# A change to a kernel

A Trainium2 kernel in raw Bass. Each change is traced through the code before it is run; then its result is given, and at the end why.

## The inputs

From the reference program:

~~~python
D_MODEL = 1024
BATCH = 1
SEQ = 128
DEPTH = 2
DEC_BATCH = 1
DEC_SEQ = 512
PAST_LEN = 128
GRID_W = 64
N_MIXERS = 2
N_MLA_LAYERS = (DEPTH + 1) // 2
N_NAT_LAYERS = DEPTH // 2
MLA_HEADS = 16
MLA_NOPE_DIM = 64
MLA_ROPE_DIM = 32
MLA_V_DIM = 64
MLA_Q_LORA = 384
MLA_KV_LORA = 256
MLA_IN_DIM = MLA_Q_LORA + MLA_KV_LORA + MLA_ROPE_DIM
MLA_SCALE = (MLA_NOPE_DIM + MLA_ROPE_DIM) ** -0.5
ROPE_THETA = 10000.0
NAT_HEADS = 16
NAT_HEAD_DIM = D_MODEL // NAT_HEADS
NAT_SCALE = NAT_HEAD_DIM ** -0.5
WIN_H = 8
WIN_W = 16
Q_COLS = WIN_W
K_COLS = 2 * WIN_W
N_COL_BLOCKS = GRID_W // Q_COLS
N_EXPERTS = 16
N_GROUPS = 4
EXPERTS_PER_GROUP = N_EXPERTS // N_GROUPS
TOPK_GROUPS = 1
TOP_K = 2
D_EXPERT = 256
Q_BLOCK = 128
NORM_EPS = 1e-6
NEG_INF = -1e30
kernel_name = 'hybrid_mla_natten_grouped_moe_diffusion_step'
~~~

The reference program's inputs, by name, type and shape:

~~~text
x_prompt: float32 [1, 128, 1024]
x_sample: float32 [1, 512, 1024]
cache_mla_ckv: float32 [1, 1, 128, 256]
cache_mla_krope: float32 [1, 1, 128, 32]
cache_nat_k: float32 [1, 1, 128, 16, 64]
cache_nat_v: float32 [1, 1, 128, 16, 64]
c: float32 [1, 1024]
c_ctx: float32 [1024]
w_ada: float32 [2, 1024, 6144]
b_ada: float32 [2, 6144]
norm_mix: float32 [2, 1024]
norm_ffn: float32 [2, 1024]
norm_final: float32 [1024]
mla_w_in: float32 [1, 1024, 672]
mla_q_norm: float32 [1, 384]
mla_w_uq: float32 [1, 384, 1536]
mla_kv_norm: float32 [1, 256]
mla_w_ukv: float32 [1, 256, 2048]
mla_w_o: float32 [1, 1024, 1024]
nat_w_qkv: float32 [1, 1024, 3072]
nat_rpb: float32 [1, 16, 15, 31]
nat_w_o: float32 [1, 1024, 1024]
w_router: float32 [1024, 16]
router_bias: float32 [16]
moe_w_gate: float32 [2, 16, 1024, 256]
moe_w_up: float32 [2, 16, 1024, 256]
moe_w_down: float32 [2, 16, 256, 1024]
~~~

## The kernel

This version passes the check below. Parts that the changes do not touch are left out, as marked.

~~~python
from contextlib import ExitStack
import numpy as np
import concourse.bass as bass
from concourse import mybir
F32 = mybir.dt.float32
I32 = mybir.dt.int32
U32 = mybir.dt.uint32
ALU = mybir.AluOpType
ACT = mybir.ActivationFunctionType
AXX = mybir.AxisListType.X
P = 128
D = 1024
KD = D // P
NT = 5
CTX = 4
TOK = NT * P
DEPTH = 2
# ... lines 18 to 21 left out
QL, KVL = 384, 256
# ... lines 23 to 25 left out
E, G4, DE = 16, 4, 256
EPS = 1e-6
NEG = -1e30
# ... lines 29 to 41 left out
C_ID, C_TRI, C_ONE = 0, 128, 256
# ... lines 43 to 52 left out
C_FREE = 1078
# ... lines 54 to 61 stand in the diff
    c[:, C_ID:C_ID + P] = np.eye(P)
    c[:, C_TRI:C_TRI + P] = p[:, None] < p[None, :]
    c[:, C_ONE:C_ONE + P] = 1.0
    qc, kc = p // ROWS, np.arange(LOCAL) // ROWS
# ... lines 66 to 68 left out
        at = C_MASK + n * LOCAL
# ... lines 70 to 91 left out
    k[:, K_IOTA:K_IOTA + P] = np.arange(1, P + 1)
    k[:, K_LT:K_LT + E * E] = (np.arange(E)[None, :] < np.arange(E)[:, None]).reshape(-1)
# ... lines 94 to 99 stand in the diff
        def sem(name):
            return ctx.enter_context(nc.semaphore(name))
        def sb(name, n, parts=P, dt=F32):
            return ctx.enter_context(nc.sbuf_tensor(name, [parts, n], dt))
        const = sb("const", NCONST)
        X = sb("resid", NT * D)
        W = sb("weights", 3 * 4096)
        HT = sb("ht", KD * TOK)
        R = sb("rows", 6 * D)
        BIG = sb("big", 20480)
# ... lines 110 to 114 left out
        latG = sb("latG", QL + KVL)
        st = sb("stats", 160)
        rt = sb("route", 1340 + 96)
        rti = sb("slot_of", 6 * NT, P, U32)
        rtx = sb("tiles", 40, 1, I32)
        wrt = sb("wrouter", KD * E)
        info = sb("info", 30)
        rbias = rt[:, 1420:1436]
        PS = ctx.enter_context(nc.psum_tensor("PS", [P, 8 * 512], F32))
        mod = modT[:, :].rearrange("p (x c k) -> p x c k", x=2, c=2)
        ident = const[:, C_ID:C_ID + P]
        ones = const[:, C_ONE:C_ONE + 1].to_broadcast([P, P])
        tri = const[:, C_TRI:C_TRI + P]
        def x_(t):
            return X[:, t * D:(t + 1) * D]
        def row(i):
            return R[:, i * D:(i + 1) * D]
# ... lines 132 to 136 left out
        def big(off, n, k=None):
            assert off + n <= 20480
            v = BIG[:, off:off + n]
            return v if k is None else v.rearrange("p (k n) -> p k n", k=k)
        def bank(b, n=512, at=0):
            return PS[:, b * 512 + at:b * 512 + at + n]
        hT = HT[:, :].rearrange("p (k t) -> p k t", k=KD)
        OT = hT
        HB = [big(7296 + i * D, D) for i in range(NT)]
        HM = [big(5120 + i * D, D) for i in range(NT)]
        tmpw = [big(13824 + i * 512, 512) for i in range(2)]
# ... lines 148 to 167 left out
        kcT = big(19456, 1024, KD)
        biasb = [R[:, i * 1152:(i + 1) * 1152].rearrange("p (v k) -> p v k", v=3) for i in range(4)]
# ... lines 170 to 179 stand in the diff
        moved_tok = big(1552, 13)
# ... lines 181 to 189 left out
        lgT = [big(7040 + i * P, P) for i in range(2)]
# ... lines 191 to 193 left out
        zero = big(3400, D)
        rk = big(0, NK)
# ... lines 196 to 201 stand in the diff
        gfin = HT[:, 4096:4096 + D]
        at_token = big(2304, NT * P)
        def part_at(l, t):
            at = (0, 2, 4, 6, (6, 0)[l])[t] * 512
            return PS[:, at:at + D]
        modD = nc.dram_tensor("modrows", [DEPTH, 2, 6 * D], F32).ap()
        toepD = nc.dram_tensor("toeplitz", [H, 2 * ROWS, TLEN], F32).ap()
        hD, xD = ([nc.dram_tensor(f"{n}rows{l}", [TOK + 2 * P, D], F32).ap() for l in range(DEPTH)] for n in "hx")
        s_const, s_x, s_vec, s_par, s_ck = (sem(n) for n in ("const_in", "x_in", "vec_in", "gains_and_router_in", "mlacache_in"))
# ... lines 211 to 215 left out
        n_sd, n_rs, n_ha, n_hd, n_tr, n_ta, n_td = (sem(f"norm_{n}") for n in (
            "sqrt", "rstd", "scaled", "h_dve", "transposed", "hT_act", "hT_dve"))
        n_st = sem("norm_stored")
        STORED = ("f0", "f1", "fin")
        def stored(norm):
            return 16 * NT * (2, 4, 5)[STORED.index(norm)]
        def upto(norm, tiles):
# ... lines 223 to 228 stand in the diff
            return STORED.index(norm) * NT + tiles
        x_rdy = sem("x_ready")
        r_ab = sem("rows_in")
        r_g = sem("gates_in")
        m_acc = sem("ada_sums_on_dve")
        m_mm, m_b, m_cp, m_st, m_tr, m_md = (sem(f"ada_{n}") for n in ("products", "bias_in", "rows", "stored", "transposed", "columns"))
        w_in = [sem(f"w_in{i}") for i in range(5)]
        w_half = sem("w_in3_second_half")
        g_mm, g_ea, g_ed = (sem(f"products_{x}") for x in ("done", "taken_act", "taken_dve"))
        AT_MM = {"win": 0, "uq": 10, "wo0": 42, "vproj": 52, "wo1": 62}
        AT_EA = {"win": 0, "uq": 5, "vproj": 21}
        AT_ED = {"win": 0, "uq": 5, "wo0": 21, "vproj": 31, "wo1": 32}
# ... lines 241 to 254 left out
        b_in = [sem(f"bias_in{i}") for i in range(4)]
        b_ok = sem("bias_masked")
        qk_mm, qk_ea = sem("qkT_done"), sem("qkT_act")
        kc_in, kc_tr, kc_ta = sem("natcache_in"), sem("kc_ko_transposed"), sem("kcT_kout_act")
# ... lines 259 to 265 stand in the diff
        e_gw, e_dw, e_gi, e_ys = ([[sem(f"moe{l}_{n}{i}") for i in range(2)] for l in range(DEPTH)] for n in (
            "gateup_in", "down_in", "rows_in", "y_stored"))
        e_tab, e_next = ([sem(f"moe{l}_{n}") for l in range(DEPTH)] for n in ("tables_ready", "last_tiles_moved"))
        c_in = [sem(f"x_back{t}") for t in range(NT)]
        e_sel = sem("last_slots_in_token_order")
        c_part, c_sum = sem("last_rows_in_token_order"), sem("x_summed")
        (e_tr, e_ta, e_td, e_gu, e_sg, e_ga, e_ac, e_at, e_ae, e_dn, e_gr, e_yd) = (
            [sem(f"moe{l}_{n}") for l in range(DEPTH)] for n in (
                "rowsT", "rowsT_act", "rowsT_dve", "gateup", "sigmoid", "silu", "acts", "actsT", "actsT_sbuf",
                "down", "gate_rows", "y_rows"))
# ... lines 276 to 278 left out
        LOADS = [[("ada", 0, j) for j in FRONT] + [("win", 0, 0), ("win", 0, 1), ("uq", 0, 0), ("uq", 0, 1), ("ukv", 0, 0)]
# ... lines 280 to 282 left out
        SLOTS_ = [[0, 1, 2, 3, 0, 1, 2, 0, 2] + [0, 1] * 4 + [0, 1] + [2] * 4,
# ... lines 284 to 298 left out
        def w_rank(g, n):
            every = SLOTS_[0] + SLOTS_[1]
# ... lines 301 to 318 left out
        def last_in(slot, g, n):
            every = [(i, x) for y in range(2) for i, x in zip(SLOTS_[y], LOADS[y])]
# ... lines 321 to 337 left out
        def rinv_spread(l, w):
            at = 108 + 2 * (w % 2)
            dst = spread_rinv[l][:, w % 2 * P:(w % 2 + 1) * P].rearrange("p (x n) -> p x n", x=2)
# ... lines 341 to 345 left out
        def _(sp):
# ... lines 347 to 376 left out
            for l in range(DEPTH):
# ... lines 378 to 385 left out
                if l == 1:
                    for h in range(4, H, 2):
                        sp.wait_ge(a_mx, 2 * NW + 10 * (h // 2 - 1))
# ... lines 389 to 395 stand in the diff
                    load_gu(3)
# ... lines 397 to 451 left out
        def _(pool):
            chain = [0]
            def link(ins):
                chain[0] += 1
                ins.then_inc(s_pool, 1)
                pool.wait_ge(s_pool, chain[0])
# ... lines 458 to 506 left out
            def rotate(src, dst, t, nh):
                cs, sn = (const[:, c + 16 * t:c + 16 * t + 16].rearrange("p (x i) -> p x i", x=2).unsqueeze(1).to_broadcast([P, nh, 2, 8])
                          for c in (C_COS, C_SIN))
                tm = [ropet[:, n, 0:nh] for n in range(4)]
# ... lines 511 to 517 left out
            def halves(v, nh):
# ... lines 519 to 525 left out
            pool.nop().then_inc(l_qr, 1)
            pool.wait_ge(g_ea, AT_EA["uq"] + 10)
            pool.wait_ge(g_ed, AT_ED["uq"] + 10)
            for t in range(4):
                v = q[:, t, :].rearrange("p (h n) -> p h n", h=H)[:, :, NOPE:QD].rearrange("p h (x f i) -> p h x f i", x=2, f=2)
                link(rotate(v, v, t, H))
# ... lines 532 to 537 stand in the diff
                pool.dma_start(nvc, a["natv"]).then_inc(kc_in, 16)
# ... lines 539 to 541 left out
                def bias_masks(h):
                    pool.wait_ge(b_in[h % 4], 48 * (h // 4 + 1) + 16)
                    for n, v in enumerate((0, 2)):
                        mask = const[:, C_MASK + n * LOCAL:C_MASK + (n + 1) * LOCAL]
                        b = biasb[h % 4][:, v, P:]
# ... lines 547 to 552 stand in the diff
                for j in range(2):
                    pool.wait_ge(g_ea, AT_EA["vproj"] + 9)
                    pool.wait_ge(g_ed, AT_ED["vproj"] + 1)
                    cols = slice(j * 512, (j + 1) * 512)
# ... lines 557 to 559 left out
                pool.dma_start(o["v"], nv[:, CTX, :]).then_inc(s_out, 16)
                for h in range(H):
                    bias_masks(h)
            pay = rt[:, 1290:1310]
            for l in range(DEPTH):
                if l == 1:
                    attention_1()
# ... lines 567 to 582 stand in the diff
                rows_of(tok_at[:, 2:3], 0)
                def add_rows(token, par):
                    pool.indirect_dma_start(xD[l], bass.IndirectOffsetOnAxis(ap=token.bitcast(U32), axis=0),
# ... lines 586 to 628 left out
        def _(pe):
            def transpose(dst, src, n=P):
                return pe.transpose(dst, src, const[0:n, C_ID:C_ID + n])
# ... lines 632 to 661 left out
            def mod_transpose(i):
                pe.wait_ge(m_cp, i + 1)
                if col_rank(i) >= 2:
# ... lines 665 to 702 stand in the diff
                pe.wait_ge(rr_m, (NT + 1) * l + t + 2)
                if t >= 2:
                    pe.wait_ge(rr_hot, 7 * l + t)
# ... lines 706 to 721 stand in the diff
                    ins = pe.matmul(bank(6, 2 * TILES), place[:, n, :], paid[:, n], start=(n == 0), stop=(n == 2 * NT - 1))
                ins.then_inc(rr_cnt, 1)
            def first_rows(l, tiles, halves=(0, 1)):
# ... lines 725 to 734 stand in the diff
                for t in range(NT):
                    ins = pe.matmul(bank(6, 1), hot[1][:, t, :], pay2[:, t:t + 1], start=(t == 0), stop=(t == NT - 1))
                ins.then_inc(rr_cnt, 1)
# ... lines 738 to 922 left out
            def out_projection(l):
                name = f"wo{l}"
# ... lines 925 to 970 stand in the diff
                    pe.wait_ge(e_gi[l][par], gi)
                    for c in range(KD):
                        ins = transpose(bank(3, P, c * P), gat[par][:, c * P:(c + 1) * P])
                    ins.then_inc(e_tr[l], 1)
# ... lines 975 to 1151 left out
        def _(act):
            chain = [0]
            def link(ins):
                chain[0] += 1
                ins.then_inc(s_act, 1)
                act.wait_ge(s_act, chain[0])
            def rms(s, t):
# ... lines 1159 to 1161 left out
                act.activation(sd[:, t:t + 1], ss[:, t:t + 1], ACT.Sqrt, scale=1.0 / D, bias=const[:, C_EPS:C_EPS + 1]).then_inc(n_sd, 1)
            def warm(func):
                act.activation(st[:, 140:141], const[:, C_EPS:C_EPS + 1], func)
            def f_stage(l):
                s = f"f{l}"
                def store(t):
# ... lines 1168 to 1206 stand in the diff
                        act.wait_ge(c_sum, NT + t + 1)
                        rms("fin", t)
                    if t >= 2:
                        v = t - 2
                        act.wait_ge(n_ha, plain("fin", v + 1))
                        act.dma_start(o["y"][v * P:(v + 1) * P, :], HB[v]).then_inc(n_st, 16)
                act.wait_ge(n_st, stored("fin"))
# ... lines 1214 to 1332 left out
            def moe(l):
                def rows_T(ready, b=3):
                    act.wait_ge(e_tr[l], ready)
                    act.activation(gatT[:, 0:4, :], bank(b).rearrange("p (c n) -> p c n", c=4), ACT.Copy).then_inc(e_ta[l], 1)
                def sigmoid(ready, free):
                    act.wait_ge(e_gu[l], ready)
# ... lines 1339 to 1345 stand in the diff
                    rows_T(n + 2)
# ... lines 1347 to 1363 left out
            def v_out(u):
                act.wait_ge(g_mm, AT_MM["vproj"] + u + 1)
                t, j = WIN[u]
                act.activation(nv[:, t, j * 512:(j + 1) * 512], bank(4 + u % 2), ACT.Copy).then_inc(g_ea, 1)
            for t in range(NT + 1):
                if t < NT:
                    act.wait_ge(c_sum, t + 1)
# ... lines 1371 to 1377 stand in the diff
                    ins.then_inc(n_ta, 1)
# ... lines 1379 to 1383 left out
            act.activation(kcT[:, :, :], bank(0, D).rearrange("p (c n) -> p c n", c=KD), ACT.Copy).then_inc(kc_ta, 1)
            for n in range(16):
                act.wait_ge(qk_mm, n + 1)
                u = QK[n]
                dst = qT[:, u, :] if u < 8 else kT[:, u - 8, :]
# ... lines 1389 to 1412 left out
        def _(dve):
            chain = [0]
            def link(ins):
                chain[0] += 1
                ins.then_inc(s_dve, 1)
                dve.wait_ge(s_dve, chain[0])
            def tt(dst, x, y, op):
                return dve.tensor_tensor(dst, x, y, op)
            def rstd(s, t):
                i = NORMS.index(s)
                sd, rs = (st[:, n + 5 * i:n + 5 * i + 5] for n in (25, 50))
                dve.wait_ge(n_sd, upto(s, t + 1))
                dve.reciprocal(rs[:, t:t + 1], sd[:, t:t + 1]).then_inc(n_rs, 1)
            def norm_fin():
                i = NORMS.index("fin")
                rs = st[:, 50 + 5 * i:55 + 5 * i]
# ... lines 1429 to 1612 left out
            for w in range(NW + 2):
# ... lines 1614 to 1629 left out
                    o_out(0, w - 2)
# ... lines 1631 to 1640 stand in the diff
                    ins = dve.tensor_scalar(tok_at[:, r::2].bitcast(U32), toks[:, r:STAT:2], spare, 2048.0, ALU.min, ALU.add)
# ... lines 1642 to 1648 left out
            def f_stage(l):
                s = f"f{l}"
                i = NORMS.index(s)
# ... lines 1652 to 1670 stand in the diff
                    return dve.tensor_reduce(dst, src, AXX, op)
                def x_half(t, j):
                    u = 2 * t + j
                    dve.wait_ge(g_mm, AT_MM[f"wo{l}"] + u + 1)
# ... lines 1675 to 1782 stand in the diff
                w4 = wide.rearrange("p (e f) -> p e f", f=E)
                link(tt(w4, rk[:, K_LT:K_LT + E * E].rearrange("p (e f) -> p e f", f=E), ext.unsqueeze(1).to_broadcast([P, E, E]), ALU.mult))
# ... lines 1785 to 1790 stand in the diff
                link(tt(pos, pos, rank, ALU.add))
                link(tt(pos, pos, const[:, C_T128:C_T128 + E].unsqueeze(1).to_broadcast([P, NT, E]), ALU.add))
                for c in range(2):
                    link(tt(tm, oh[c], pos, ALU.mult))
                    link(reduce(sm[8 + c], tm, ALU.add))
# ... lines 1796 to 1821 left out
            def moe(l):
# ... lines 1823 to 1836 left out
                def gate_rows(token, first, second):
# ... lines 1838 to 1843 left out
                    dve.scalar_tensor_tensor(out=grow, in0=row(5), scalar=rs_[:, 121:122], in1=grow, op0=ALU.mult, op1=ALU.add).then_inc(e_gr[l], 1)
                def y_out(ready, gates, par, free):
                    dve.wait_ge(e_dn[l], ready)
                    dve.wait_ge(e_gr[l], gates)
                    if free is not None:
# ... lines 1849 to 1855 stand in the diff
# ... lines 1856 to 1900 left out
            for t in range(NT + 1):
                if t < NT - 1:
                    x_sum(0, t + 1)
                if t < NT:
                    rstd("m1", t)
                    dve.wait_ge(n_rs, upto("m1", t + 1))
                    at = 50 + 5 * NORMS.index("m1") + t
                    dve.tensor_scalar(HM[t], x_(t), st[:, at:at + 1], None, ALU.mult).then_inc(n_ha, 1)
                if t == NT:
# ... lines 1910 to 1916 stand in the diff
                    ins.then_inc(n_td, 1)
# ... lines 1918 to 1995 left out
    ins = {n[3:]: nc.dram_tensor(n, v.shape, F32, kind="ExternalInput").ap() for n, v in arrays.items()}
# ... lines 1997 to 2004 left out
~~~

## The check

Each version is built for the chip and then run in the instruction-level simulator with its race detector on. The run must end, and the outputs must be finite and agree with the reference within bounds. A version can fail by a data race, a semaphore race, a deadlock, NaN or inf, wrong values, a read of memory that it has not written, or a refusal by the build. The simulator fills memory that was never written with NaN and refuses most reads of bytes that still belong to an earlier tile.

## Change 1, to the kernel above

~~~diff
--- before.py
+++ after.py
@@ -54,8 +54,8 @@
 C_SEL = 300
 C_PICK = 286
 NCONST = 1083
-K_IOTA, K_LT, K_STEP, K_BASE, K_FIRST = 0, 128, 384, 388, 404
-NK = 420
+K_IOTA, K_LT, K_STEP, K_BASE, K_FIRST, K_TIE = 0, 128, 384, 388, 404, 420
+NK = 436
 def constants():
     c = np.zeros((P, NCONST + NK), np.float32)
     p = np.arange(P)
@@ -94,6 +94,7 @@
     k[:, K_STEP:K_STEP + 4] = np.arange(1, NT) * P
     k[:, K_BASE:K_BASE + E] = P * (E - 1) - first_tile
     k[:, K_FIRST:K_FIRST + E] = E - np.arange(E)
+    k[:, K_TIE:K_TIE + 16] = (np.arange(4)[None, :] < np.arange(4)[:, None]).reshape(-1)
     return c
 def build(nc, a, o):
     with ExitStack() as ctx:
@@ -170,10 +171,10 @@
         Pn = [[W[:, 4096 + (2 * i + j) * 384:4096 + (2 * i + j + 1) * 384] for j in range(2)] for i in range(3)]
         PTn = [W[:, 6400 + i * 896:6400 + (i + 1) * 896] for i in range(2)]
         gat = HB[0:2]
-        gatT = big(11776, D, KD)
-        sig = big(12800, DE)
-        actv = big(13056, DE)
-        actT = big(13312, DE, 2)
+        gatT = big(12416, D, KD)
+        sig = big(19712, DE)
+        actv = big(19968, DE)
+        actT = big(20224, DE, 2)
         yb = [big(13568 + i * D, D) for i in range(2)]
         grow = big(512, D)
         last_tok = big(1536, 15)
@@ -196,6 +197,9 @@
         hot = [big(at, NT * P).rearrange("p (t n) -> p t n", t=NT) for at in (512, 1152)]
         rs_ = big(1792, 128)
         pay2 = big(1920, NT)
+        f_rows, f_col = latG[0:32, 0:P], latG[:, 128:160].rearrange("p (c x k) -> p c x k", c=2, x=2)
+        wrf = latG[:, 160:416].rearrange("p (c k e) -> p c k e", c=2, e=E)
+        wsum, lbias = (latG[:, at:at + 2 * E].rearrange("p (c e) -> p c e", c=2) for at in (416, 448))
         upto_M = [rt[:, MZ:MZ + E]] + [big(6400 + t * E, E) for t in range(NT - 1)]
         GU = [big(2304, 4096), big(15616, 4096), W[:, 0:4096], W[:, 4096:8192], HT[:, 0:4096]]
         DN = [W[:, 8192:10240], W[:, 10240:12288], R[:, 0:2048], R[:, 2048:4096]]
@@ -223,6 +227,8 @@
             return NORMS.index(norm) * NT + tiles
         def hcol(norm, tiles):
             return upto(norm, tiles) + (3 if norm != "m0" else 0)
+        def turned(norm, halves):
+            return {"m0": 0, "f0": NT, "m1": 3 * NT, "f1": 4 * NT}[norm] + halves
         def plain(norm, tiles):
             return ("m0", "m1", "fin").index(norm) * NT + tiles
         def hrow(norm, tiles):
@@ -259,7 +265,8 @@
         ko_out = sem("kout_stored")
         vs_in = sem("v_shifted")
         rr_lt, rr_lc, rr_lg, rr_sg, rr_m, rr_cnt, rr_tot, rr_tab, rr_hot, rr_info = (sem(n) for n in (
-            "logitsT_parts", "logitsT_copied", "logits", "scores", "choice", "ranks", "choices_summed", "tile_table", "first_slots", "first_info"))
+            "logitsT_parts", "logitsT_copied", "logits", "scores", "choice", "ranks", "shift_logits_and_choices_summed", "tile_table", "first_slots", "first_info"))
+        rr_ls = sem("logits_scaled")
         u_in = [sem(f"expert_gateup_in{i}") for i in range(5)]
         d_in = [sem(f"expert_down_in{i}") for i in range(4)]
         DNS = (4, 4, 3, 3)
@@ -389,7 +396,7 @@
                         bias_in_head(h)
                         bias_in_head(h + 1)
                     sp.wait_ge(a_o, 2 * NW)
-                    sp.wait_ge(r_g, 32 * 3)
+                    sp.wait_ge(r_g, 96 + 64)
                     sp.wait_ge(r_ab, 80 * 2)
                     load_gu(0)
                     load_gu(1)
@@ -532,6 +539,12 @@
             pool.nop().then_inc(l_qr, 1)
             for i in range(4, 12):
                 mod_rows(i)
+            def router_in(l):
+                pool.wait_ge(m_st, 32 * 8 * (l + 1))
+                for c in range(2):
+                    at = ((l * 2 + c) * 48 + 24) * P
+                    pool.dma_start(latG[16 * c:16 * c + 16, 0:P], bass.AP(modD.tensor, at, [[P, 16], [1, P]])).then_inc(r_g, 16)
+            router_in(0)
             def attention_1():
                 pool.wait_ge(c_in[NT - 1], 16)
                 pool.dma_start(kcr, a["natk"]).then_inc(kc_in, 16)
@@ -547,6 +560,7 @@
                         pool.tensor_tensor(b, b, mask, ALU.add).then_inc(b_ok, 1)
                 for i in range(16, 24):
                     mod_rows(i)
+                router_in(1)
                 pool.wait_ge(kc_ta, 2)
                 pool.dma_start(o["k"], kout).then_inc(ko_out, 16)
                 pool.wait_ge(ko_out, 16)
@@ -567,16 +581,17 @@
                 s = f"f{l}"
                 pool.wait_ge(a_o, NW * (l + 1))
                 pool.wait_ge(m_st, 32 * 8 * (l + 1))
+                pool.wait_ge(r_g, 96 * l + 32)
                 gates_in(f"m{l}", l, 16)
                 rows_in(s, l, 24)
                 pool.dma_start(rk, a["const"][:, NCONST:]).then_inc(r_ab, 16)
-                pool.wait_ge(x_rdy, hrow(s, NT))
+                pool.wait_ge(x_rdy, 2 * hrow(s, NT))
                 gates_in(s, l, 40)
                 def rows_of(token, par):
                     pool.indirect_dma_start(gat[par], None, hD[l], bass.IndirectOffsetOnAxis(
                         ap=token.bitcast(U32), axis=0)).then_inc(e_gi[l][par], 16)
                 pool.wait_ge(n_st, stored(s))
-                pool.wait_ge(n_tr, upto(s, NT))
+                pool.wait_ge(n_tr, turned(s, 2 * NT))
                 pool.wait_ge(rr_info, 2 * l + 1)
                 rows_of(first_tok, 1)
                 pool.wait_ge(rr_info, 2 * l + 2)
@@ -665,38 +680,40 @@
                     pe.wait_ge(m_md, col_rank(i) - 1)
                 transpose(PS[:, mod_at(i):mod_at(i) + P], modrow[:, :]).then_inc(m_tr, 1)
             def x_transposes(s, t):
-                if s[0] == "f":
-                    pe.wait_ge(n_hd, 2 * hrow(s, t + 1) - 1)
-                else:
-                    pe.wait_ge(n_ha, plain(s, t + 1))
-                back = 1 if s[0] == "f" else 2
-                if t >= back:
-                    pe.wait_ge(n_ta, hcol(s, t + 1 - back))
-                    pe.wait_ge(n_td, hcol(s, t + 1 - back))
-                b = 0 if s[0] == "f" else 2 * (t % 2)
+                pe.wait_ge(n_ha, plain(s, t + 1))
+                if t >= 2:
+                    pe.wait_ge(n_ta, hcol(s, t - 1))
+                    pe.wait_ge(n_td, hcol(s, t - 1))
+                b = 2 * (t % 2)
                 for c in range(KD):
-                    if s[0] == "f" and c == 4:
-                        pe.wait_ge(n_hd, 2 * hrow(s, t + 1))
                     ins = transpose(bank(b, P, c * P), (HM if s == "m1" else HB)[t][:, c * P:(c + 1) * P])
+                ins.then_inc(n_tr, 1)
+            def row_transposes(l, t, j):
+                s = f"f{l}"
+                pe.wait_ge(x_rdy, 2 * hrow(s, t) + j + 1)
+                if t:
+                    pe.wait_ge(n_td if j else n_ta, hcol(s, t))
+                for c in range(4 * j, 4 * j + 4):
+                    ins = transpose(bank(0, P, c * P), x_(t)[:, c * P:(c + 1) * P])
                 ins.then_inc(n_tr, 1)
             def logit_parts(l, t):
                 s = f"f{l}"
                 pe.wait_ge(n_ta, hcol(s, t + 1))
                 pe.wait_ge(n_td, hcol(s, t + 1))
                 if t == 0:
-                    pe.wait_ge(s_par, 64)
+                    pe.wait_ge(rr_tot, 2 * l + 1)
                     pe.wait_ge(rr_m, (NT + 1) * l + 1)
                 at = 3 * 512 + t % 2 * P
                 for k in range(2):
                     for g in range(4):
                         n = 2 * g + k
-                        ins = pe.matmul(PS[32 * g:32 * g + E, at:at + P], wrt[:, n * E:(n + 1) * E], hT[:, n, t * P:(t + 1) * P],
+                        ins = pe.matmul(PS[32 * g:32 * g + E, at:at + P], wrf[:, t // CTX, n], hT[:, n, t * P:(t + 1) * P],
                                         start=(k == 0), stop=(k == 1))
                 ins.then_inc(rr_lt, 1)
             def logits(l, t):
                 pe.wait_ge(rr_lc, NT * l + t + 1)
                 if t:
-                    pe.wait_ge(rr_sg, NT * l + t)
+                    pe.wait_ge(rr_ls, NT * l + t)
                 pe.matmul(bank(6, E, t * E), lgT[t % 2], const[:, C_SEL:C_SEL + E], start=True, stop=True).then_inc(rr_lg, 1)
             M = [rt[:, MZ + t * E:MZ + (t + 1) * E] for t in range(NT)]
             def counts(l, t):
@@ -706,16 +723,17 @@
                 if 1 <= t < NT - 1:
                     pe.matmul(bank(7, E, t * E), ones, upto_M[t - 1], start=True, stop=False)
                 pe.matmul(bank(7, E, t * E), tri, M[t], start=(t == 0), stop=True).then_inc(rr_cnt, 1)
+            def router_columns(l):
+                pe.wait_ge(r_g, 96 * l + 32)
+                pe.transpose(bank(6, 32, 6 * E), f_rows, const[0:32, C_ID:C_ID + 32]).then_inc(rr_cnt, 1)
+            def shift_logits(l):
+                pe.wait_ge(rr_tot, 2 * l + 1)
+                pe.matmul(bank(6, 2 * E, 6 * E), ones, latG[:, 416:416 + 2 * E], start=True, stop=True).then_inc(rr_cnt, 1)
             def totals(l):
-                pe.wait_ge(rr_tot, l + 1)
+                pe.wait_ge(rr_tot, 2 * l + 2)
                 pe.matmul(bank(2, E, E), ones, upto_M[NT - 1], start=True, stop=True).then_inc(rr_cnt, 1)
             def sums_below(l):
                 pe.matmul(bank(7, E, (NT - 1) * E), ones, upto_M[NT - 2], start=True, stop=False)
-            def zeroed(l):
-                for b in range(2):
-                    pe.wait_ge(g_ed, AT_ED[f"wo{l}"] + 2 * NT - 1 + b)
-                    pe.matmul(bank(4 + b), ones, const[:, C_TRI:C_TRI + 1].to_broadcast([P, 512]), start=True, stop=False)
-                    first_rows(l, (0, 1), (b,))
             def tile_tables(l):
                 pe.wait_ge(rr_hot, 7 * l + 7)
                 for n in range(2 * NT):
@@ -725,10 +743,13 @@
                 for t in tiles:
                     pe.wait_ge(rr_hot, 7 * l + t + 1)
                     for b in halves:
+                        pe.wait_ge(n_hd, 2 * hrow(f"f{l}", t) + b + 1)
+                        if t == 0:
+                            pe.wait_ge(g_ed, AT_ED[f"wo{l}"] + 2 * NT - 1 + b)
                         for c in range(4):
                             k = 4 * b + c
                             ins = pe.matmul(bank(4 + b, P, c * P), HB[t][:, k * P:(k + 1) * P], hot[0][:, t, :],
-                                            start=False, stop=(t == NT - 1 and c == 3))
+                                            start=(t == 0 and c == 0), stop=(t == NT - 1 and c == 3))
                 return ins
             def first_tokens(l):
                 pe.wait_ge(rr_hot, 7 * l + 6)
@@ -925,46 +946,44 @@
                 s = f"f{l}"
                 w = [w_(w_wait(pe, name, 0, j), KD, 512) for j in range(2)]
                 pe.wait_ge(a_o, NW * (l + 1))
+                router_columns(l)
                 for t in range(NT):
                     for j in range(2):
                         u = 2 * t + j
                         if u >= 2:
                             pe.wait_ge(g_ed, AT_ED[name] + u - 1)
                         for k in range(KD):
-                            if u == 2 * NT - 2 and k == 4:
-                                x_transposes(s, t - 1)
-                            if u == 2 * NT - 1 and k == 2:
+                            if t and j == 0 and k == 4:
+                                row_transposes(l, t - 1, 0)
+                                row_transposes(l, t - 1, 1)
+                            if t and j == 1 and k == 2:
                                 logits(l, t - 1)
-                            if u == 2 * NT - 1 and k == 6:
+                            if t >= 2 and j == 1 and k == 6:
                                 counts(l, t - 2)
                             ins = pe.matmul(bank(4 + j), OT[:, k, t * P:(t + 1) * P], w[j][:, k, :], start=(k == 0), stop=(k == KD - 1))
                         ins.then_inc(g_mm, 1)
+                        if u == 0:
+                            shift_logits(l)
                         if j == 0 and t:
                             if l == 0:
                                 mod_transpose(11 + t)
-                            if t < NT - 1:
-                                x_transposes(s, t - 1)
-                            else:
-                                logit_parts(l, t - 1)
-                    if 1 <= t < NT - 1:
-                        logit_parts(l, t - 1)
-                    if 2 <= t < NT - 1:
-                        counts(l, t - 2)
-                    if 1 <= t < NT - 1:
-                        logits(l, t - 1)
+                            logit_parts(l, t - 1)
                     if l == 0 and t < 4:
                         ada(1, t)
-                zeroed(l)
-                x_transposes(s, NT - 1)
+                row_transposes(l, NT - 1, 0)
                 counts(l, NT - 2)
+                first_rows(l, (0,), (0,))
+                row_transposes(l, NT - 1, 1)
+                first_rows(l, (0,), (1,))
                 logit_parts(l, NT - 1)
+                first_rows(l, (1,))
                 logits(l, NT - 1)
                 first_rows(l, (2, NT - 2))
                 sums_below(l)
                 counts(l, NT - 1)
+                totals(l)
                 first_rows(l, (NT - 1,)).then_inc(e_tr[l], 1)
                 first_tokens(l)
-                totals(l)
             def moe(l):
                 trips = None
                 def rows_T(par, gi):
@@ -1168,39 +1187,31 @@
                     act.wait_ge(n_hd, 2 * hrow(s, t + 1))
                     act.dma_start(hD[l][t * P:(t + 1) * P, :], HB[t]).then_inc(n_st, 16)
                 def columns(t):
-                    act.wait_ge(n_tr, upto(s, t + 1))
+                    act.wait_ge(n_tr, turned(s, 2 * t + 1))
                     act.activation(hT[:, 0:4, t * P:(t + 1) * P], bank(0).rearrange("p (c n) -> p c n", c=4), ACT.Copy).then_inc(n_ta, 1)
                 def scores(t):
-                    act.wait_ge(rr_lg, NT * l + t + 1)
-                    act.activation(rt[:, t * E:(t + 1) * E], bank(6, E, t * E), ACT.Sigmoid).then_inc(rr_sg, 1)
+                    act.wait_ge(rr_ls, NT * l + t + 1)
+                    sc = rt[:, t * E:(t + 1) * E]
+                    act.activation(sc, sc, ACT.Sigmoid).then_inc(rr_sg, 1)
                 def parts(t):
                     act.wait_ge(rr_lt, NT * l + t + 1)
                     act.activation(lgT[t % 2], bank(3, P, t % 2 * P), ACT.Copy).then_inc(rr_lc, 1)
-                def columns_2(t):
-                    act.activation(hT[:, 4:8, t * P:(t + 1) * P], bank(1).rearrange("p (c n) -> p c n", c=4), ACT.Copy).then_inc(n_td, 1)
                 warm(ACT.Sqrt)
                 for t in range(NT):
                     if t:
+                        columns(t - 1)
                         store(t - 1)
-                        columns(t - 1)
-                        if t == NT - 1:
-                            columns_2(t - 1)
                         parts(t - 1)
-                        if t == NT - 1:
-                            scores(t - 1)
-                            warm(ACT.Sqrt)
-                    act.wait_ge(x_rdy, hrow(s, t + 1))
+                        scores(t - 1)
+                        warm(ACT.Sqrt)
+                    if t == NT - 1:
+                        columns(t)
+                    act.wait_ge(x_rdy, 2 * hrow(s, t + 1))
                     act.dma_start(xD[l][t * P:(t + 1) * P, :], x_(t)).then_inc(n_st, 16)
                     rms(s, t)
-                    if 1 <= t < NT - 1:
-                        scores(t - 1)
-                        warm(ACT.Sqrt)
-                warm(ACT.Sigmoid)
+                    warm(ACT.Sigmoid)
+                scores(NT - 1)
                 store(NT - 1)
-                columns(NT - 1)
-                columns_2(NT - 1)
-                parts(NT - 1)
-                scores(NT - 1)
             def norm_fin():
                 for t in range(NT + 2):
                     if t < NT:
@@ -1339,7 +1350,6 @@
                     if free is not None:
                         act.wait_ge(e_ga[l], free)
                     act.activation(sig, bank(0, DE), ACT.Sigmoid).then_inc(e_sg[l], 1)
-                act.wait_ge(n_st, stored(f"f{l}"))
                 rows_T(1, 4)
                 for n in range(STAT):
                     sigmoid(n + 1, n or None)
@@ -1371,7 +1381,7 @@
                     rms("m1", t)
                 if t >= 1:
                     v = t - 1
-                    act.wait_ge(n_tr, upto("m1", v + 1))
+                    act.wait_ge(n_tr, turned("m1", v + 1))
                     for k in range(4):
                         ins = act.activation(hT[:, k, v * P:(v + 1) * P], bank(2 * (v % 2), P, k * P), ACT.Identity,
                                              scale=mod[:, 1, v // CTX, k:k + 1], bias=mod[:, 0, v // CTX, k:k + 1])
@@ -1631,10 +1641,10 @@
                 if w < NW:
                     rinv(0, w)
             def info_out(l):
-                dve.wait_ge(rr_cnt, 8 * l + 6)
+                dve.wait_ge(rr_cnt, 10 * l + 9)
                 dve.tensor_scalar(first_tok.bitcast(U32), bank(6, 1), const[:, C_SPARE:C_SPARE + 1], 2048.0, ALU.min, ALU.add).then_inc(rr_info, 1)
             def tables_out(l):
-                dve.wait_ge(rr_cnt, 8 * l + 8)
+                dve.wait_ge(rr_cnt, 10 * (l + 1))
                 toks, gates = bank(6, TILES), bank(6, TILES, TILES)
                 for r in range(2):
                     spare = const[:, C_SPARE + r:C_SPARE + r + 1]
@@ -1652,19 +1662,22 @@
                 rs = st[:, 50 + 5 * i:55 + 5 * i]
                 def v3(at, n=80, t=NT):
                     return rt[:, at:at + n].rearrange("p (t e) -> p t e", t=t)
-                sc, bi, ms, tm, pos = (v3(c) for c in (0, 80, 160, 560, 640))
+                sc, bi, tm, pos = (v3(c) for c in (0, 80, 560, 640))
                 oh = [v3(320), v3(400)]
                 M = v3(MZ)
-                hi, lo = rs_[:, 0:8], rs_[:, 8:16]
-                g_a, g_b, g_c, gm = (rs_[:, 16 + 4 * n:20 + 4 * n] for n in range(4))
-                key = rs_[:, 32:48]
+                two = rs_[:, 0:16].rearrange("p (g j) -> p g j", j=4)
+                behind = rt[:, 160:240].rearrange("p (t g j) -> p t g j", t=NT, j=4)
+                gm = rt[:, 240:260].rearrange("p (t g) -> p t g", t=NT)
+                even = rt[:, 720:784].rearrange("p (g i j) -> p g i j", g=G4, i=4)
+                ahead = rt[:, 784:912].rearrange("p (g i j) -> p g i j", g=G4, i=4)
+                g_a, key = rs_[:, 16:20], rs_[:, 20:24]
                 mx, km = rs_[:, 48:49], rs_[:, 49:50]
                 u2 = rs_[:, 50:60].rearrange("p (t e) -> p t e", t=NT)
                 sm = [rt[:, 920 + 5 * n:925 + 5 * n] for n in range(12)]
                 ext, base = (rt[:, 1000 + 16 * n:1016 + 16 * n] for n in range(2))
                 tx, cmp_, at = rt[0:1, 1100:1140], rt[0:1, 1140:1284], rt[:, 1290:1310]
                 wide = big(2048, 256)
-                first = rk[:, K_FIRST:K_FIRST + E]
+                first = rk[:, K_FIRST:K_FIRST + G4]
                 rank = bank(7, 80).rearrange("p (t e) -> p t e", t=NT)
                 total = bank(2, E, E)
                 def reduce(dst, src, op):
@@ -1675,108 +1688,121 @@
                     tt(tmpw[j], bank(4 + j), row(4 + t // CTX)[:, j * 512:(j + 1) * 512], ALU.mult).then_inc(g_ed, 1)
                     dve.wait_ge(g_ed, AT_ED[f"wo{l}"] + u + 1)
                     xs = x_(t)[:, j * 512:(j + 1) * 512]
-                    ins = tt(xs, xs, tmpw[j], ALU.add)
-                    if j == 1:
-                        ins.then_inc(x_rdy, 1)
+                    tt(xs, xs, tmpw[j], ALU.add).then_inc(x_rdy, 1)
+                def h_scaled(t, j):
+                    if j == 0:
+                        rstd(s, t)
+                        if t == 0:
+                            dve.wait_ge(r_ab, 80 * (l + 1))
+                        dve.wait_ge(n_rs, upto(s, t + 1))
+                    n = slice(j * 512, (j + 1) * 512)
+                    return dve.scalar_tensor_tensor(out=HB[t][:, n], in0=x_(t)[:, n], scalar=rs[:, t:t + 1], in1=row(t // CTX)[:, n],
+                                                    op0=ALU.mult, op1=ALU.mult)
+                def h_shifted(t, j):
+                    n = slice(j * 512, (j + 1) * 512)
+                    tt(HB[t][:, n], HB[t][:, n], row(2 + t // CTX)[:, n], ALU.add).then_inc(n_hd, 1)
                 def h_rows(t):
-                    rstd(s, t)
-                    if t == 0:
-                        dve.wait_ge(r_ab, 80 * (l + 1))
-                    dve.wait_ge(n_rs, upto(s, t + 1))
                     for j in range(2):
-                        n = slice(j * 512, (j + 1) * 512)
-                        link(dve.scalar_tensor_tensor(out=HB[t][:, n], in0=x_(t)[:, n], scalar=rs[:, t:t + 1], in1=row(t // CTX)[:, n],
-                                                      op0=ALU.mult, op1=ALU.mult))
-                        tt(HB[t][:, n], HB[t][:, n], row(2 + t // CTX)[:, n], ALU.add).then_inc(n_hd, 1)
+                        link(h_scaled(t, j))
+                        h_shifted(t, j)
                 def columns(t):
-                    dve.wait_ge(n_tr, upto(s, t + 1))
+                    dve.wait_ge(n_tr, turned(s, 2 * t + 2))
                     dve.tensor_copy(hT[:, 4:8, t * P:(t + 1) * P], bank(1).rearrange("p (c n) -> p c n", c=4)).then_inc(n_td, 1)
-                def groups(t):
+                def parts(t):
+                    dve.wait_ge(rr_lt, NT * l + t + 1)
+                    dve.tensor_copy(lgT[t % 2], bank(3, P, t % 2 * P)).then_inc(rr_lc, 1)
+                def logits_out(t):
+                    dve.wait_ge(rr_lg, NT * l + t + 1)
+                    dve.scalar_tensor_tensor(out=sc[:, t, :], in0=bank(6, E, t * E), scalar=rs[:, t:t + 1], in1=lbias[:, t // CTX],
+                                             op0=ALU.mult, op1=ALU.add).then_inc(rr_ls, 1)
+                def choose(t):
                     dve.wait_ge(rr_sg, NT * l + t + 1)
                     if t == 0:
                         dve.wait_ge(s_par, 64)
                     link(tt(bi[:, t, :], sc[:, t, :], rbias, ALU.add))
-                    b = bi[:, t, :].rearrange("p (g q j) -> p g q j", q=2, j=2)
-                    h4, l4 = (v.rearrange("p (g q) -> p g q", q=2) for v in (hi, lo))
-                    tt(h4, b[:, :, :, 0], b[:, :, :, 1], ALU.max)
-                    link(tt(l4, b[:, :, :, 0], b[:, :, :, 1], ALU.min))
-                    tt(g_a, h4[:, :, 0], h4[:, :, 1], ALU.max)
-                    tt(g_b, h4[:, :, 0], h4[:, :, 1], ALU.min)
-                    link(tt(g_c, l4[:, :, 0], l4[:, :, 1], ALU.max))
-                    link(tt(g_b, g_b, g_c, ALU.max))
-                    link(tt(g_a, g_a, g_b, ALU.add))
-                def first_max(dst, v, n, minus):
-                    link(reduce(mx, v, ALU.max))
-                    link(dve.scalar_tensor_tensor(out=key[:, 0:n], in0=v, scalar=mx, in1=first[:, 0:n], op0=ALU.is_equal, op1=ALU.mult))
-                    link(reduce(km, key[:, 0:n], ALU.max))
-                    if minus:
-                        link(dve.tensor_scalar(dst, first[:, 0:n], km, 1.0, ALU.is_equal, ALU.subtract))
-                    else:
-                        link(dve.tensor_scalar(dst, first[:, 0:n], km, None, ALU.is_equal))
-                def choose(t):
-                    first_max(gm, g_a, G4, True)
-                    m = ms[:, t, :]
-                    link(dve.scalar_tensor_tensor(out=m.rearrange("p (g j) -> p g j", j=4), in0=gm.unsqueeze(2).to_broadcast([P, G4, 4]), scalar=-NEG,
-                                                  in1=bi[:, t, :].rearrange("p (g j) -> p g j", j=4), op0=ALU.mult, op1=ALU.add))
-                    for c in range(2):
-                        first_max(oh[c][:, t, :], m, E, False)
-                        if c == 0:
-                            link(dve.scalar_tensor_tensor(out=m, in0=oh[0][:, t, :], scalar=3 * NEG, in1=m, op0=ALU.mult, op1=ALU.add))
-                    ins = tt(M[:, t, :], oh[0][:, t, :], oh[1][:, t, :], ALU.add)
-                    if t in (0, NT - 1):
+                    b = bi[:, t, :].rearrange("p (g j) -> p g j", j=4)
+                    other = b.unsqueeze(2).to_broadcast([P, G4, 4, 4])
+                    mine = b.unsqueeze(3).to_broadcast([P, G4, 4, 4])
+                    link(tt(even, other, mine, ALU.is_equal))
+                    tt(ahead[:, :, :, 0:4], other, mine, ALU.is_gt)
+                    link(tt(ahead[:, :, :, 4:8], even, rk[:, K_TIE:K_TIE + 16].rearrange("p (i j) -> p i j", j=4).unsqueeze(1).to_broadcast([P, G4, 4, 4]),
+                            ALU.mult))
+                    place_in = behind[:, t]
+                    link(reduce(place_in, ahead, ALU.add))
+                    link(dve.scalar_tensor_tensor(out=two, in0=place_in, scalar=2.0, in1=b, op0=ALU.is_lt, op1=ALU.mult))
+                    link(reduce(g_a, two, ALU.add))
+                    link(reduce(mx, g_a, ALU.max))
+                    link(dve.scalar_tensor_tensor(out=key, in0=g_a, scalar=mx, in1=first, op0=ALU.is_equal, op1=ALU.mult))
+                    link(reduce(km, key, ALU.max))
+                    link(dve.tensor_scalar(gm[:, t], first, km, None, ALU.is_equal))
+                    ins = dve.scalar_tensor_tensor(out=M[:, t, :].rearrange("p (g j) -> p g j", j=4), in0=place_in, scalar=2.0,
+                                                   in1=gm[:, t].unsqueeze(2).to_broadcast([P, G4, 4]), op0=ALU.is_lt, op1=ALU.mult)
+                    if t == 0:
                         ins.then_inc(rr_m, 1)
+                    elif t == NT - 1:
+                        ins.then_inc(rr_m, 1)
+                        dve.wait_ge(rr_m, (NT + 1) * (l + 1))
+                        tt(upto_M[t], upto_M[t - 1], M[:, t, :], ALU.add).then_inc(rr_tot, 1)
                     else:
                         link(ins)
                         tt(upto_M[t], upto_M[t - 1], M[:, t, :], ALU.add).then_inc(rr_m, 1)
                 def first_places(t):
-                    dve.wait_ge(rr_cnt, 8 * l + max(t + 1, 2))
+                    dve.wait_ge(rr_cnt, 10 * l + max(t + 3, 4))
                     link(dve.scalar_tensor_tensor(out=u2[:, t], in0=rank[:, t, 0:EXPERT[1] + 1:EXPERT[1]], scalar=1.0, in1=M[:, t, 0:EXPERT[1] + 1:EXPERT[1]], op0=ALU.add, op1=ALU.mult))
                     dve.tensor_scalar(hot[0][:, t, :], rk[:, K_IOTA:K_IOTA + P], u2[:, t, 0:1], None, ALU.is_equal).then_inc(rr_hot, 1)
                 dve.memset(bank(3, 2 * P), 0.0).then_inc(rr_m, 1)
-                dve.wait_ge(r_g, 32 * (2 * l + 1))
+                dve.wait_ge(rr_cnt, 10 * l + 1)
+                link(dve.tensor_copy(latG[:, 128:160], bank(6, 32, 6 * E)))
+                dve.wait_ge(s_par, 64)
+                router = wrt[:, :].rearrange("p (k e) -> p k e", e=E)
+                for c in range(2):
+                    tt(wrf[:, c], router, f_col[:, c, 1].unsqueeze(2).to_broadcast([P, KD, E]), ALU.mult)
+                    link(tt(latG[:, 0:P].rearrange("p (k e) -> p k e", e=E), router, f_col[:, c, 0].unsqueeze(2).to_broadcast([P, KD, E]), ALU.mult))
+                    link(reduce(wsum[:, c], latG[:, 0:P].rearrange("p (k e) -> p e k", e=E), ALU.add))
+                dve.nop().then_inc(rr_tot, 1)
+                dve.wait_ge(r_g, 96 * l + 64)
                 for t in range(NT):
+                    if t:
+                        columns(t - 1)
                     if t == NT - 1:
                         first_places(0)
                         first_places(1)
                     x_half(t, 0)
+                    if t == 0:
+                        dve.wait_ge(rr_cnt, 10 * l + 2)
+                        link(dve.tensor_copy(latG[:, 448:448 + 2 * E], bank(6, 2 * E, 6 * E)))
                     if t and l == 0:
                         mod_columns(11 + t)
-                    if 1 <= t < NT - 1:
-                        columns(t - 1)
-                    if t == NT - 1:
-                        groups(t - 1)
+                    if t:
+                        logits_out(t - 1)
                         choose(t - 1)
-                    x_half(t, 1)
                     if t == NT - 1:
                         first_places(2)
+                    x_half(t, 1)
                     if l == 0 and t < 4:
                         mod_copy(12 + t)
-                    h_rows(t)
-                    if 1 <= t < NT - 1:
-                        groups(t - 1)
-                        choose(t - 1)
-                first_places(NT - 2)
+                    if t < NT - 1:
+                        h_rows(t)
+                t = NT - 1
+                columns(t)
+                first_places(t - 1)
+                link(h_scaled(t, 0))
+                parts(t)
+                h_shifted(t, 0)
+                logits_out(t)
+                link(h_scaled(t, 1))
+                choose(t)
+                h_shifted(t, 1)
+                first_places(t)
                 dve.tensor_scalar(pay2, const[:, C_TOK:C_TOK + NT], 2048.0, None, ALU.subtract)
-                groups(NT - 1)
-                choose(NT - 1)
-                first_places(NT - 1)
                 for t in range(NT):
                     ins = dve.tensor_scalar(hot[1][:, t, :], rk[:, K_IOTA:K_IOTA + P], u2[:, t, 1:2], None, ALU.is_equal)
                 ins.then_inc(rr_hot, 1)
-                tt(upto_M[NT - 1], upto_M[NT - 2], M[:, NT - 1, :], ALU.add).then_inc(rr_tot, 1)
-                link(tt(tm, oh[0], sc, ALU.mult))
-                link(reduce(sm[4], tm, ALU.add))
-                link(tt(tm, oh[1], sc, ALU.mult))
-                link(reduce(sm[5], tm, ALU.add))
-                dve.wait_ge(n_st, stored(s))
-                dve.wait_ge(e_tr[l], 1)
-                dve.tensor_copy(gatT[:, 4:8, :], bank(5).rearrange("p (c n) -> p c n", c=4)).then_inc(e_td[l], 1)
-                info_out(l)
-                link(tt(sm[6], sm[4], sm[5], ALU.add))
-                link(dve.reciprocal(sm[7], sm[6]))
-                for c in range(2):
-                    tt(sm[10 + c], sm[4 + c], sm[7], ALU.mult)
-                dve.wait_ge(rr_cnt, 8 * l + 7)
+                every = gm.rearrange("p t g -> p (t g)").unsqueeze(2).to_broadcast([P, NT * G4, 4])
+                link(dve.scalar_tensor_tensor(out=rt[:, 320:400].rearrange("p (n j) -> p n j", j=4), in0=rt[:, 160:240].rearrange("p (n j) -> p n j", j=4),
+                                              scalar=1.0, in1=every, op0=ALU.is_lt, op1=ALU.mult))
+                link(tt(oh[1], M, oh[0], ALU.subtract))
+                dve.wait_ge(rr_cnt, 10 * l + 8)
                 w3 = wide[:, 0:E * 4].rearrange("p (e j) -> p e j", j=4)
                 link(tt(w3, total.unsqueeze(2).to_broadcast([P, E, 4]), rk[:, K_STEP:K_STEP + 4].unsqueeze(1).to_broadcast([P, E, 4]), ALU.is_gt))
                 link(reduce(ext, w3, ALU.add))
@@ -1785,6 +1811,17 @@
                 link(reduce(base, w4, ALU.add))
                 incl = rt[:, 1032:1048]
                 tt(incl, base, ext, ALU.add)
+                dve.wait_ge(e_tr[l], 1)
+                dve.tensor_copy(gatT[:, 4:8, :], bank(5).rearrange("p (c n) -> p c n", c=4)).then_inc(e_td[l], 1)
+                dve.wait_ge(n_st, stored(s))
+                info_out(l)
+                for c in range(2):
+                    link(tt(tm, oh[c], sc, ALU.mult))
+                    link(reduce(sm[4 + c], tm, ALU.add))
+                link(tt(sm[6], sm[4], sm[5], ALU.add))
+                link(dve.reciprocal(sm[7], sm[6]))
+                for c in range(2):
+                    tt(sm[10 + c], sm[4 + c], sm[7], ALU.mult)
                 link(dve.scalar_tensor_tensor(out=base, in0=base, scalar=float(P), in1=rk[:, K_BASE:K_BASE + E], op0=ALU.mult, op1=ALU.add))
                 link(dve.scalar_tensor_tensor(out=pos, in0=rank, scalar=float(P), in1=base.unsqueeze(1).to_broadcast([P, NT, E]),
                                               op0=ALU.is_ge, op1=ALU.mult))
@@ -1849,7 +1886,7 @@
                         dve.wait_ge(e_ys[l][par], free)
                     tt(yb[par][:, 0:512], bank(1), grow[:, 0:512], ALU.mult)
                     tt(yb[par][:, 512:], bank(2), grow[:, 512:], ALU.mult).then_inc(e_yd[l], 1)
-                dve.wait_ge(r_g, 32 * (2 * l + 2))
+                dve.wait_ge(r_g, 96 * (l + 1))
                 tables_out(l)
                 for n in range(STAT):
                     if n == 2:
@@ -1910,7 +1947,7 @@
                     v_out(1)
                 if t >= 1:
                     v = t - 1
-                    dve.wait_ge(n_tr, upto("m1", v + 1))
+                    dve.wait_ge(n_tr, turned("m1", v + 1))
                     for k in range(4, 8):
                         ins = dve.tensor_scalar(hT[:, k, v * P:(v + 1) * P], bank(2 * (v % 2) + 1, P, (k - 4) * P),
                                                 mod[:, 1, v // CTX, k:k + 1], mod[:, 0, v // CTX, k:k + 1], ALU.mult, ALU.add)
~~~

### Trace

1. The hunks, in order.
 - Constants: `K_TIE` at 420, `NK` 420 to 436, a 4x4 table `j < i`.
 - BIG: `gatT` to 12416, `sig` 19712, `actv` 19968, `actT` 20224. `latG` gains `f_rows`, `f_col`, `wrf`, `wsum`, `lbias`.
 - `turned` counts `n_tr`; `rr_ls` is new; `rr_tot` takes two increments a layer.
 - SP: the `r_g` wait becomes 160. Pool: `router_in`, 96 `r_g` a layer, doubled `x_rdy`.
 - PE: `row_transposes` from X in halves, `wrf` weights, `router_columns`, `shift_logits`, `zeroed` removed, a new order.
 - ACT: no `columns_2`, an in-place sigmoid, `n_st` wait of `moe` removed.
 - DVE: router preparation, `logits_out`, a ranking `choose`, a new tail, new `rr_cnt` numbers, `turned("m1")`.

2. Arithmetic. Does scaling X after the product give the same logits? The old row is `x*rs*row(t//CTX) + row(2+t//CTX)`. The new logit is `rs * (x . (scale*W)) + shift . W`, through `wrf`, and through `wsum` summed over partitions by `ones`. Offset 24*P is 3*D, the same 24 as `rows_in(s, l, 24)`. Transposed column `16c+8x+k` holds element `k*128+p` of shift (x=0) or scale (x=1), the order `mod[:, 0]`, `mod[:, 1]` also has. No added one appears on the DMA-loaded rows in `h_scaled`, so none is missing in `wrf`. `f_col[:, c, 1]` is [P,8]. This agrees.

3. `r_g`. Layer 0: `router_in` 32, gates 64, then 96; layer 1 the same from 96. PE waits `96l+32`, and Pool waits that too before `gates_in`, so no gate DMA can stand in for the router rows. The second gates follow `x_rdy` of 10, which DVE reaches only after `r_g >= 96l+64`. `router_in(1)` follows the whole of moe(0), where DVE waited for 96. Each value has one meaning.

4. `router_in(0)`: can `m_st` reach 256 there? Pool has just run `mod_rows` 4 to 11, eight of them, and the old wait after attention used the same 256. Rows 4 to 11 of 512 cover 2D to 6D, so 3D to 5D is stored. Are `latG` columns 0:128 still gains in use? Pool has waited for the `uq` products, which need the normalised query latents. The other columns are written after `a_o`. The gain readers themselves are left out.

5. `rr_cnt` by layer: columns 1, shift 2, counts 3 to 7, totals 8, first tokens 9, tables 10. `first_places` waits `max(t+3, 4)`: 4, 4, 5, 6, 7. `info_out` waits 9, tables 10, `total` 8. All match PE order.

6. Bank 6. Column 96:128 is transposed, copied under `link`, then `rr_tot` 2l+1 releases `shift_logits`. The increment sits on a `nop`, which the Trainium skill (PSUM) says is no completion signal. Both preceding chains end in `link(reduce(...))`, whose wait precedes the `nop`; `wrf` writes were earlier in the FIFO. Can `logits(0)` write bank 6 during the copy to column 448? It follows `logit_parts(0)`, which needs `n_td` from `columns(0)`, issued after the linked copy. Later logits wait for `rr_ls` of the preceding read. Closed.

7. Transposes, first trip. At t=1, j=0, k=4, PE waits `x_rdy` 1 and 2, writes banks 0 and 1, and reaches `n_tr` 2 past the base. ACT waits `2t+1`, DVE `2t+2`. Reuse waits `n_ta` for bank 0 and `n_td` for bank 1. Bases are 0, 5, 15, 20, matching ten increments in each f norm. `hT` aliases `OT`: tile t-1 is overwritten only after PE transposes issued behind both of its projections. Middle and last trips keep this.

8. Does the interleave deadlock? Trip t=1: ACT `columns(0)`, `store(0)` (rows ready from DVE t=0), `parts(0)` after u=2, PE `logits(0)` inside u=3, DVE `logits_out(0)`, ACT `scores(0)`, DVE `choose(0)`, then `x_half(1,1)` after u=3. No arrow returns. Trip t=4: DVE places 0 and 1 need counts 1 from t=3. PE `counts(2)` at u=9 needs `rr_hot` 2 and choice 2, both ready; `first_places(2)` then precedes `x_half(4,1)`. u=9 needs only `g_ed` 8. Closed.

9. Tail. PE: first half transpose, `counts(3)` (`rr_hot` 3, `rr_m` 5), rows 0 half 0, second half transpose, rows 0 half 1, parts, rows 1, logits. DVE: `columns(4)`, `first_places(3)`, scaled half, `parts(4)` after `rr_lt` 5, `logits_out(4)`, `choose(4)`, `h_shifted(4,1)`. ACT: `columns(4)`, `rms(4)`, `scores(4)`, `store(4)`. Every wait is met by an instruction earlier in this sequence. `sums_below` writes bank 7 after `first_rows` waited `rr_hot` 4, so the DVE read is over. `rr_lc` is raised by DVE once, but PE had passed 4 before `logit_parts(4)`.

10. Bank 3: `logit_parts(4)` follows `n_ta` of `columns(4)`, which ACT issues after `parts(3)` in strict FIFO. No collision.

11. `zeroed` removed. Do half rows accumulate properly? For each bank the first matmul has `start=(t == 0 and c == 0)`. The Trainium skill (PSUM) states it clears the bits of the whole bank on the written quadrants, here all four; c=1 to 3 then overwrite, and t>0 adds. Banks 4 and 5 are free by `g_ed` 9 and 10. Each `HB` half is awaited by `n_hd`.

12. `choose`. `other` varies over j, `mine` over i; place is the count greater plus equal with j<i. `(place<2)*b` sums the top two, group ties take the largest `first`. `place<1` gives `oh[0]`, `M - oh[0]` gives `oh[1]`. Patterns have three free dimensions, as the passing `rotate` operands have. `ahead` ends at 912, before `sm` at 920. `gm` at 240:260 would hurt only if `MZ` lies there; its value is left out. `rr_m` totals 6: memset, t=0, three sums, last M.

13. Moved buffers. `gatT` 12416:13440 starts where `HB[4]` ends (7296+5120=12416) and ends before `yb` 13568 and `tmpw` 13824. That is what the removed ACT wait on `n_st` guarded. `sig` starts where `GU[1]` ends, 19712; `actT` ends at 20480. `kcT` overlaps, but it lives only in layer-1 attention, between the two moes. `gat[0:2]` is refilled by Pool after `n_st` and `rr_info`, which follows every `first_rows`. `rk` ends at 436, below `hot` at 512.

14. SP waits for expert loads into HT and R are left out; the printed consumers give no conflict. In-place sigmoid is ordered by `rr_ls` and `rr_sg`.

15. Nothing printed fails. The riskiest new access is `gatT` being filled while `store(4)` may still read `HB[4]`; `gatT = big(12416, D, KD)` separates them exactly. Residual risk lies in `MZ` and the early `latG` readers. The forecast is a pass.

Verdict before the run: it passes the check (chance of passing: 82 in 100).

### Result

The version passed the check. It also gave the right result on a Trainium2 chip.

## Why change 1 passed

A near version failed with a semaphore race:

~~~text
SemaphoreRace: PE (I-4059) waits for semaphore $126 gates_in >= 32, which can be met by Pool (I-797) (incremented it to 16), Pool (I-798) (incremented it to 32) and also by Pool (I-801) (incremented it to 48), Pool (I-802) (incremented it to 64): on hardware the wait may pass after either.
~~~

From that version to this one:

~~~diff
--- before.py
+++ after.py
@@ -172,8 +172,8 @@
         PTn = [W[:, 6400 + i * 896:6400 + (i + 1) * 896] for i in range(2)]
         gat = HB[0:2]
-        gatT = big(11776, D, KD)
-        sig = big(12800, DE)
-        actv = big(13056, DE)
-        actT = big(13312, DE, 2)
+        gatT = big(12416, D, KD)
+        sig = big(19712, DE)
+        actv = big(19968, DE)
+        actT = big(20224, DE, 2)
         yb = [big(13568 + i * D, D) for i in range(2)]
         grow = big(512, D)
@@ -582,4 +582,5 @@
                 pool.wait_ge(a_o, NW * (l + 1))
                 pool.wait_ge(m_st, 32 * 8 * (l + 1))
+                pool.wait_ge(r_g, 96 * l + 32)
                 gates_in(f"m{l}", l, 16)
                 rows_in(s, l, 24)
@@ -1350,5 +1351,4 @@
                         act.wait_ge(e_ga[l], free)
                     act.activation(sig, bank(0, DE), ACT.Sigmoid).then_inc(e_sg[l], 1)
-                act.wait_ge(n_st, stored(f"f{l}"))
                 rows_T(1, 4)
                 for n in range(STAT):
~~~

The change puts the router-row loads on `r_g`, the semaphore that also counts the gate loads. In `router_in`, two DMAs each do `.then_inc(r_g, 16)`, and PE in `router_columns` waits `r_g` at `96 * l + 32` before it transposes `f_rows`. The place that could break most easily is the next producer: `gates_in(f"m{l}", l, 16)` adds 32 more to the same semaphore.

The near version shows this. Its message has PE waiting for `gates_in >= 32`, which I-797 and I-798 can meet (16, 32), and also I-801 and I-802 (48, 64). The first pair is likely the router rows and the second the first gates. Pool waited for `a_o` and `m_st` between the two pairs, but had no wait on `r_g` there. The Trainium skill on DMA says that with two DMAs in flight on one semaphore, the later one's early engine completions can fill the count before the earlier one has landed.

The passing version has `pool.wait_ge(r_g, 96 * l + 32)` before `gates_in`, so the gates are issued only after the router rows have fully arrived. The next values are separated too: DVE waits `96 * l + 64`, and the second gates follow `x_rdy` at `2 * hrow(s, NT)`. The rule comes from the message and that page.

The trace in hindsight. The forecast was right. Step 3 decided it: it found that Pool itself waits for `96l+32` before `gates_in`, so no gate DMA can stand in for the router rows. That is the fault of the near version.

Step 13 gives the right bounds for `gatT`, 12416 to 13440, beside `HB[4]` ending at 12416, and links them to the removed `n_st` wait.

Step 4 rested on left-out readers of `latG`, step 12 on the value of `MZ`, and step 14 on left-out SP waits. The result settles these doubts for the tested build: no race or wrong value came from them in the simulator, and the chip result was right.

To carry over. When a change adds DMAs to a semaphore that already counts other DMAs, and any engine waits on an intermediate value, check that the increments which that wait does not count are ordered after the wait or after the increments that it counts. A wait for the full first count on the issuing queue, before it issues the next ones, is one way.
